# A change to a kernel

A Trainium2 kernel in Tile. Each change is traced through the code before it is run; then its result is given, and at the end why.

## The inputs

From the reference program:

~~~python
D_MODEL = 1024
BATCH = 1
SEQ = 256
DEPTH = 1
N_HEADS = 8
HEAD_DIM = 64
ATTN_WIDTH = N_HEADS * HEAD_DIM
MOBA_BLOCK = 256
MOBA_TOPK = 3
Q_CHUNK = 64
ROPE_THETA = 500000.0
ROT_DIM = HEAD_DIM // 4
CONV_GROUPS = 8
CONV_WIDTH = 512
CONV_K = 3
D_FF = 2816
FFN_CONV_K = 3
GATE_WIDTH = 2 * D_MODEL
IN_WIDTH = 3 * ATTN_WIDTH + 3 * CONV_WIDTH + GATE_WIDTH
DEEPNORM_ALPHA = (2.0 * DEPTH) ** 0.25
DEEPNORM_BETA = (8.0 * DEPTH) ** -0.25
LN_EPS = 1e-5
kernel_name = "hybrid_moba_shortconv_convffn_deepnorm"
_drawn_inputs = setup_inputs
def setup_inputs(seed: int = 0) -> dict:
    key = jax.random.key(seed)
    ks = jax.random.split(key, 16)
    f32 = jnp.float32
    nrm = lambda k, shape, s: jax.random.normal(k, shape, f32) * s
    return {
        "x": jax.random.normal(ks[0], (BATCH, SEQ, D_MODEL), f32),
        "positions": jnp.broadcast_to(jnp.arange(SEQ, dtype=jnp.int32), (BATCH, SEQ)),
        "w_in": nrm(ks[1], (DEPTH, D_MODEL, IN_WIDTH), D_MODEL ** -0.5),
        "b_gate": nrm(ks[2], (DEPTH, GATE_WIDTH), 0.1),
        "w_attn_out": nrm(ks[3], (DEPTH, ATTN_WIDTH, D_MODEL), ATTN_WIDTH ** -0.5),
        "conv_w_mix": nrm(ks[4], (DEPTH, CONV_K, CONV_WIDTH), CONV_K ** -0.5),
        "w_conv_out": nrm(ks[5], (DEPTH, CONV_WIDTH, D_MODEL), CONV_WIDTH ** -0.5),
        "w_o": nrm(ks[6], (DEPTH, D_MODEL, D_MODEL), DEEPNORM_BETA * D_MODEL ** -0.5),
        "ln1_g": 1.0 + nrm(ks[7], (DEPTH, D_MODEL), 0.02),
        "ln1_b": nrm(ks[8], (DEPTH, D_MODEL), 0.02),
        "w_up": nrm(ks[9], (DEPTH, D_MODEL, 2 * D_FF), D_MODEL ** -0.5),
        "conv_w_ffn": nrm(ks[10], (DEPTH, FFN_CONV_K, 2 * D_FF), FFN_CONV_K ** -0.5),
        "w_down": nrm(ks[11], (DEPTH, D_FF, D_MODEL), DEEPNORM_BETA * D_FF ** -0.5),
        "ln2_g": 1.0 + nrm(ks[12], (DEPTH, D_MODEL), 0.02),
        "ln2_b": nrm(ks[13], (DEPTH, D_MODEL), 0.02),
    }
def setup_inputs(seed=0):
    import zlib
    import numpy as np
    out = dict(_drawn_inputs(seed))
    spreads = {}
    factors = {'b_gate': 5.188, 'ln1_g': 2.749, 'ln1_b': 2.867, 'ln2_g': 2.891, 'ln2_b': 2.747}
    for name, (base, spread) in spreads.items():
        noise = np.random.default_rng([zlib.crc32(name.encode()), seed]).standard_normal(out[name].shape)
        drawn = base * np.exp(spread * noise) if base else spread * noise
        out[name] = __import__('jax').numpy.asarray(drawn.astype(out[name].dtype))
    for name, factor in factors.items():
        out[name] = (out[name] * factor).astype(out[name].dtype)
    return out
~~~

## The kernel

This version passes the check below. Parts that the changes do not touch are left out, as marked.

~~~python
import math
from contextlib import ExitStack
import concourse.bass as bass
import concourse.tile as tile
from concourse import mybir
from concourse._compat import with_exitstack
F32 = mybir.dt.float32
F32R = mybir.dt.float32r
BF16 = mybir.dt.bfloat16
I32 = mybir.dt.int32
U16 = mybir.dt.uint16
AF = mybir.ActivationFunctionType
ALU = mybir.AluOpType
P = 128
S = 256
D = 1024
KT = D // P
H = 8
HD = 64
AW = 512
CW = 512
DFF = 2816
NP = DFF // P
ALPHA = 2.0 ** 0.25
EPS = 1e-5
SCALE = 1.0 / math.sqrt(HD)
NEG = -1e30
INV_FREQ = [1.0, 0.1939227432012558, 0.03760603070259094, 0.007292664609849453,
            0.0014142135623842478, 0.00027424818836152554, 5.318295734468848e-05,
            1.0313385246263351e-05]
TWO_PI = 6.283185307179586
PI_LO = 3.1415925
MAGIC = 12582912.0
def two_pi_parts(n, bits):
    parts, rest = [], TWO_PI
    for _ in range(n):
        e = math.floor(math.log2(rest))
        q = 2.0 ** (e - bits + 1)
        c = math.floor(rest / q) * q
        parts.append(c)
        rest -= c
    parts.append(rest)
    return parts
CHUNK = 2048
PIECES = {0: (0, 512, 1280, 1792), 1: (0, 768, 1792)}
OFF_B, OFF_C, OFF_H, OFF_G = 3 * AW, 3 * AW + CW, 3 * AW + 2 * CW, 3 * AW + 3 * CW
TAIL = 8
LAST = 4
ROW_BLOCKS = 9
def plan():
    chunks, units, first = [], [], {}
    def chunk(*us):
        c, off = len(chunks), 0
        chunks.append([])
        for k, n, blocks in us:
            chunks[c].append(len(units))
            units.append((c, off, k, n, blocks))
            off += k * n
        assert off <= CHUNK
    def mark(name):
        first[name] = len(units)
    def cols(w, c0):
        chunk(*[(8, P, [(w, 0, 8, c0 + u * P, c0 + (u + 1) * P)]) for u in range(2)])
    def rows(w, k):
        chunk(*[(1, D, [(w, k + u, k + u + 1, 0, D)]) for u in range(2)])
    mark("qkv")
# ... lines 67 to 104 left out
def transfers(chunks, units):
    out, at = [], 0
    for c, us in enumerate(chunks):
        end = units[us[-1]][1] + units[us[-1]][2] * units[us[-1]][3]
        cuts = PIECES.get(c, (0, end))
        assert cuts[-1] == end
        out.append([])
        for a, b in zip(cuts, cuts[1:]):
            out[c].append((a, b, at))
            at += P * (b - a)
    return out
@with_exitstack
def layer_kernel(ctx: ExitStack, tc: tile.TileContext, x, wpack, cpack, ln1_g, ln1_b, ln2_g, ln2_b, out):
    nc = tc.nc
    cst = ctx.enter_context(tc.tile_pool(name="cst", bufs=1))
    big = ctx.enter_context(tc.tile_pool(name="big", bufs=1))
    wp = ctx.enter_context(tc.tile_pool(name="wp", bufs=1))
    tmp = ctx.enter_context(tc.tile_pool(name="tmp", bufs=1))
    psum = ctx.enter_context(tc.tile_pool(name="psum", bufs=4, space=bass.MemoryType.PSUM))
    single = ExitStack()
    ps_pool = single.enter_context(tc.tile_pool(name="qk", bufs=2, space=bass.MemoryType.PSUM))
    ctx.enter_context(tc.manual_schedule())
    def acc_bank(name):
        return psum.tile([P, 512], F32, tag="acc", name=name)
    def ps_bank(name):
        return ps_pool.tile([P, 512], F32, tag="ps", name=name)
    def scratch(shape, name, bufs=None, tag="scr"):
        return tmp.tile(shape, F32, tag=tag, name=name, bufs=bufs or 6)
    halves = None
    xr = None
    RAW_BUFS, HL_BUFS = 3, 9
    RAW_HOMES = {3: "d8", 4: "e8", 5: "rows", 6: "x"}
    EARLY = RAW_BUFS + len(RAW_HOMES)
    chunks, plan_units, U = plan()
    blocks = transfers(chunks, plan_units)
    units = [dict(chunk=c, off=off, shape=(k, n), h=None, l=None) for c, off, k, n, _ in plan_units]
    raws = []
    XR_CHUNK = 26
    def issue_dma(c):
        nonlocal xr
        while len(raws) <= c and len(raws) < len(chunks):
            i = len(raws)
            if i in RAW_HOMES:
                t = big.tile([P, CHUNK], F32, tag=RAW_HOMES[i], name=f"raw{i}")
            else:
                t = wp.tile([P, CHUNK], F32, tag="raw", name=f"raw{i}", bufs=RAW_BUFS)
            raws.append(t)
            for a, b, off in blocks[i]:
                nc.sync.dma_start(t[:, a:b], wpack[off:off + P * (b - a)].rearrange("(p n) -> p n", p=P))
            if i == XR_CHUNK:
                xr = big.tile([P, 2, D], F32, tag="x", name="xr")
                nc.sync.dma_start(xr, x[0].rearrange("(t p) d -> p t d", p=P))
    LAST_UNITS = [U[("dn", i // 2)] + i % 2 for i in range(NP - LAST, NP)]
    rowsum = cst.tile([P, LAST], F32, name="rowsum")
    unread = []
    def alloc(u, part, tag):
        k, n = units[u]["shape"]
        units[u][part] = wp.tile([P, k, n], F32R, tag=tag, name=f"{tag}{u}", bufs=HL_BUFS)
    def split_start(u):
        issue_dma(units[u]["chunk"] + RAW_BUFS - 1)
        alloc(u, "h", "wh")
        alloc(u, "l", "wl")
        return units[u]["h"], units[u]["l"]
    def split_h(u):
        issue_dma(units[u]["chunk"] + RAW_BUFS - 1)
        alloc(u, "h", "wh")
        nc.scalar.activation(units[u]["h"], raw_of(u), AF.Copy)
        if u in LAST_UNITS:
            j = LAST_UNITS.index(u)
            if j == 0:
                unread.append(big.tile([P, LAST, 512], F32, tag="x", name="unread"))
            nc.scalar.activation(unread[0][:, j], raw_of(u)[:, 0, 512:D], AF.Copy, accum_out=rowsum[:, j:j + 1])
    def split_l(u):
        alloc(u, "l", "wl")
        nc.vector.tensor_tensor(units[u]["l"], raw_of(u), units[u]["h"].bitcast(F32), op=ALU.subtract)
    def raw_of(u):
        un = units[u]
        k, n = un["shape"]
        return raws[un["chunk"]][:, un["off"]:un["off"] + k * n].rearrange("p (k n) -> p k n", k=k)
    def split_part(u, k0, k1, eng=None):
        un = units[u]
        hl_split(un["h"][:, k0:k1], un["l"][:, k0:k1], raw_of(u)[:, k0:k1], eng)
    def split(u, eng=None):
        if u < len(units) and units[u]["h"] is None:
            split_start(u)
            split_part(u, 0, units[u]["shape"][0], eng)
        elif u < len(units) and units[u]["l"] is None:
            split_l(u)
    def low(l, src, h):
        nc.vector.tensor_tensor(l, src, h.bitcast(F32), op=ALU.subtract)
    def hl_split(h, l, src, eng=None):
        nc.scalar.activation(h, src, AF.Copy)
        (eng or nc.vector).tensor_tensor(l, src, h.bitcast(F32), op=ALU.subtract)
    ident = cst.tile([P, P], F32, name="ident")
# ... lines 199 to 203 left out
    def warm_up(n):
        some = nc.const_aps.tensor(1.0, (P, P), BF16)
        for i in range(n):
            nc.tensor.matmul(warm[:, 0:P], some, some, start=True, stop=True)
    warm_up(31)
    mask = cst.tile([P, 384], F32, name="mask")
# ... lines 210 to 215 left out
    MASK = [mask[:, 0:128], mask[:, 128:384]]
    PCOL = [slice(0, 128), slice(128, 384)]
    neghalf = cst.tile([P, 1], F32, name="neghalf")
    nc.gpsimd.memset(neghalf, -0.5)
    neghalf2 = cst.tile([P, 1], F32, name="neghalf2")
    ones32 = cst.tile([P, 2], F32, name="ones32")
    nc.gpsimd.memset(ones32, 1.0)
    ones = cst.tile([P, 2], F32R, name="ones")
    invf = cst.tile([P, 8], F32, name="invf")
    for i, f in enumerate(INV_FREQ):
        nc.gpsimd.memset(invf[:, i:i + 1], f)
    consts = cst.tile([P, 162], F32, name="consts")
    nc.sync.dma_start(consts, cpack)
    posi = consts[:, 160:162].bitcast(I32)
    xT = big.tile([P, KT, 2, S], F32R, tag="xT", name="xT")
    xh, xl = xT[:, :, 0], xT[:, :, 1]
    def w_ffn(tap, j):
        return consts[:, tap * 44 + j:tap * 44 + j + 1]
    def bias_gate(j):
        return consts[:, 132 + j:133 + j]
    def w_mix(tap, j):
        return consts[:, 148 + tap * 4 + j:149 + tap * 4 + j]
    cs = cst.tile([P, 2, 2, 8], F32, name="cs")
    RT = {}
    def rope_tables(part):
# ... lines 241 to 251 left out
        posf = cst.tile([P, 2], F32, name="posf")
        nc.vector.tensor_copy(posf, posi)
        ang = cst.tile([P, 2, 8], F32, name="ang")
        nc.vector.tensor_tensor(ang, posf[:, :, None].to_broadcast([P, 2, 8]),
                                invf[:, None, :].to_broadcast([P, 2, 8]), op=ALU.mult)
        n = RT["n"] = cst.tile([P, 2, 2, 8], F32, name="nrev")
        r = RT["r"] = cst.tile([P, 2, 2, 8], F32, name="rrem")
# ... lines 259 to 263 left out
    def mm3(o, ah, al, bh, bl, start, stop):
        nc.tensor.matmul(o, ah, bh, start=start, stop=False)
        nc.tensor.matmul(o, ah, bl, start=False, stop=False)
        nc.tensor.matmul(o, al, bh, start=False, stop=stop)
    def unit_rows(u, k0, banks, ah, al, first, last, ts=(0, 1)):
        un = units[u]
        nk = un["shape"][0]
        for t in ts:
            for k in range(nk):
                mm3(banks[t], ah[:, k0 + k, t * P:(t + 1) * P], al[:, k0 + k, t * P:(t + 1) * P],
                    un["h"][:, k, :], un["l"][:, k, :], first and k == 0, last and k == nk - 1)
    def cols_wide(u, bank, b, n0=0):
        un = units[u]
        for k in range(un["h"].shape[1]):
            nc.tensor.matmul(bank, un["h"][:, k, n0:n0 + P], b[:, k].rearrange("p a s -> p (a s)"), start=k == 0, stop=False)
    def cols_narrow(u, bank, b, n0=0):
        un = units[u]
        nk = un["l"].shape[1]
        for k in range(nk):
            nc.tensor.matmul(bank[:, 0:S], un["l"][:, k, n0:n0 + P], b[:, k, 0], start=False, stop=k == nk - 1)
    def cols_pair(u, second, banks, b):
        cols_wide(u, banks[-1], b)
        if second:
            cols_narrow(u - 1, banks[0], b)
            cols_narrow(u, banks[1], b)
    LA = 4
    QK = [ps_pool.tile([P, 2, AW], F32, tag="qk", name=f"qk{t}") for t in range(2)]
    qkH = qkHT = None
    qkT = big.tile([P, 2, 2, KT, P], F32R, tag="b16", name="qkT")
    vpt = big.tile([P, 3584], F32R, tag="c16", name="vpt")
    vp = vpt[:, 0:2048].rearrange("p (t g n) -> p t g n", t=2, g=4)
    PT = vpt[:, 2048:3584].rearrange("p (a j n) -> p a j n", a=2, j=2)
    aT = yT = None
    def qk_plain(t, m):
        nonlocal qkH
        if qkH is None:
            qkH = big.tile([P, 2, 2, 2 * AW], U16, tag="rows", name="qkH")
        src = QK[t][:, m].bitcast(U16).rearrange("p (h d w) -> p w h d", d=HD, w=2)
        dst = qkH[:, t].rearrange("p w (m h d) -> p w m h d", m=2, d=HD)
        nc.scalar.activation(dst[:, :, m, :, 16:HD], src[:, :, :, 16:HD], AF.Copy)
    def rope(t):
        xv = QK[t].rearrange("p a (h d) -> p (a h) d", d=HD)[:, :, 0:16].rearrange("p h (i f) -> p h i f", i=2)
        a = scratch([P, 16, 2, 8], f"ra{t}")
        b = scratch([P, 16, 2, 8], f"rb{t}")
        co = cs[:, 0, t][:, None, None, :].to_broadcast([P, 16, 2, 8])
        si = cs[:, 1, t][:, None, None, :].to_broadcast([P, 16, 2, 8])
        nc.vector.tensor_tensor(a, xv, co, op=ALU.mult)
        nc.vector.tensor_tensor(b, xv, si, op=ALU.mult)
        nc.vector.tensor_tensor(a[:, :, 0, :], a[:, :, 0, :], b[:, :, 1, :], op=ALU.subtract)
        nc.vector.tensor_tensor(a[:, :, 1, :], a[:, :, 1, :], b[:, :, 0, :], op=ALU.add)
        dst = qkH[:, t].rearrange("p w (h d) -> p w h d", d=HD)[:, :, :, 0:16]
        nc.vector.tensor_copy(dst, a.rearrange("p h i f -> p (h i f)").bitcast(U16).rearrange("p (h d w) -> p w h d", d=16, w=2))
    def qk_transpose(t):
        nonlocal qkHT
        if qkHT is None:
            qkHT = big.tile([P, 2, 16, P], U16, tag="x", name="qkHT")
        nc.sync.dma_start_transpose(qkHT[:, t], qkH[:, t].rearrange("p w n -> p (w n)"))
    QW = {}
    def qk_words(e, t):
        w = QW[e, t] = scratch([P, 2, S], f"qw{e}{t}", tag="pr", bufs=2)
        src = qkHT[:, t].rearrange("p (w m g) q -> p w m (g q)", w=2, m=2)[:, :, :, e * 256:(e + 1) * 256]
        dst = w.rearrange("p m n -> p (m n)").bitcast(U16)
        if STEPS["qwE"][2 * e + t]:
            nc.vector.tensor_copy(dst.rearrange("p (m n w) -> p w m n", m=2, w=2), src)
        else:
            nc.scalar.activation(dst.rearrange("p (m n w) -> p m n w", m=2, w=2), src.rearrange("p w m n -> p m n w"), AF.Copy)
    def qk_part(a, e, t):
        return qkT[:, a, t].rearrange("p (m g) q -> p m (g q)", m=2)[:, :, e * 256:(e + 1) * 256]
    def qk_h(e, t):
        nc.scalar.activation(qk_part(0, e, t), QW[e, t], AF.Copy)
    def qk_l(e, t):
        low(qk_part(1, e, t), QW[e, t], qk_part(0, e, t))
    SB, SM, PR = {}, {}, {}
# ... lines 337 to 349 left out
    def masked(p):
        st = tmp.tile([P, 16], F32, tag="st", name=f"st{p}", bufs=4)
        if p == 2:
            SM["late"] = big.tile([P, 2, 2, 384], F32, tag="rows", name="sm23")
# ... lines 354 to 362 left out
    def exps(p):
        sm, st = SM[p]
        for t in range(2):
            for j in range(2):
                i = 2 * t + j
                nc.scalar.activation(sm[:, j, PCOL[t]], sm[:, j, PCOL[t]], AF.Exp, bias=st[:, 4 + i:5 + i],
                                     accum_out=st[:, 8 + i:9 + i])
        PR[p] = (sm, st)
    def normalize(p):
        pr, st = PR[p]
        nc.vector.reciprocal(st[:, 12:16], st[:, 8:12])
        for t in range(2):
            for j in range(2):
                i = 2 * t + j
                nc.vector.tensor_scalar(pr[:, j, PCOL[t]], pr[:, j, PCOL[t]], st[:, 12 + i:13 + i], None, op0=ALU.mult)
    def words(p):
        return PR[p][0].rearrange("p j n -> p (j n)").bitcast(U16).rearrange("p (n h) -> p h n", h=2)
    def probs_halves(p):
        nonlocal halves
        if p == 0:
            halves = big.tile([P, 2, 1536], U16, tag="x", name="halves")
        nc.vector.tensor_copy(halves[:, 0].rearrange("p (h n) -> p h n", h=2), words(p))
    def probs_T(p):
        nc.sync.dma_start_transpose(halves[:, 1].rearrange("p (m q) -> p m q", q=P), halves[:, 0])
    def probs_words(p):
        src = halves[:, 1].rearrange("p (h n) -> p h n", h=2)
        if STEPS["wE"][p]:
            nc.vector.tensor_copy(words(p), src)
        else:
            nc.scalar.activation(words(p).rearrange("p h n -> p n h"), src.rearrange("p h n -> p n h"), AF.Copy)
    def probs_h(p):
        nc.scalar.activation(PT[:, 0], PR[p][0], AF.Copy)
    def probs_l(p):
        low(PT[:, 1], PR[p][0], PT[:, 0])
    def attend(p):
        o = PR[p, "o"] = ps_bank(f"av{p}").rearrange("p (j s) -> p j s", j=2)
        for j in range(2):
            js = slice(j * P, (j + 1) * P)
            for a in range(2):
                nc.tensor.matmul(o[:, j], vp[:, 0, p, js], PT[:, a, j, 0:256], start=a == 0, stop=False)
            for a in range(2):
                nc.tensor.matmul(o[:, j, P:S], vp[:, 1, p, js], PT[:, a, j, 256:384], start=False, stop=a == 1)
    def attend_out(p):
        c = PR[p, "c"] = scratch([P, 2, S], f"ac{p}")
        nc.scalar.activation(c[0:HD], PR[p, "o"][HD:P], AF.Copy)
    def attend_sum(p):
        c, o = PR[p, "c"], PR[p, "o"]
        nc.vector.tensor_tensor(c[HD:P, 0], o[0:HD, 1], c[0:HD, 1], op=ALU.add)
        nc.vector.tensor_tensor(c[0:HD, 0], o[0:HD, 0], c[0:HD, 0], op=ALU.add)
    def attend_h(p):
        nonlocal aT
        if aT is None:
            aT = big.tile([P, 4, 2, S], F32R, tag="d8", name="aT")
        nc.scalar.activation(aT[:, p, 0, :], PR[p, "c"][:, 0], AF.Copy)
    def attend_l(p):
        low(aT[:, p, 1, :], PR[p, "c"][:, 0], aT[:, p, 0, :])
    beside = {}
    def at(u, part, f, *a):
        beside.setdefault(u, {}).setdefault(part, []).append((f, a))
    def at_once(u, part, f, *a):
        beside.setdefault(u, {}).setdefault(part, []).insert(0, (f, a))
    done = {"h": 0, "l": 0}
    SPLIT_LAST = U[("up", 0)]
    def slot(u, products=None):
        if products:
            products()
        mine = beside.pop(u, {})
        for f, a in mine.get("pe", []) + mine.get("act", []):
            f(*a)
        ahead = AHEAD[u - C0] if 0 <= u - C0 < len(AHEAD) else (LA + 1, LA)
        while done["h"] <= min(u + ahead[0], SPLIT_LAST):
            if units[done["h"]]["h"] is None:
                split_h(done["h"])
            done["h"] += 1
        for f, a in mine.get("act2", []) + mine.get("first", []):
            f(*a)
        while done["l"] <= min(u + ahead[1], SPLIT_LAST):
            if units[done["l"]]["l"] is None:
                split_l(done["l"])
            done["l"] += 1
        for f, a in mine.get("dve", []):
            f(*a)
    def v_parts(t):
        o = vp[:, t].rearrange("p g (a d) -> p g a d", d=HD)
        return o[:, :, 0:4:2], o[:, :, 1:4:2], banks[2][t].rearrange("p (g j d) -> p g j d", g=4, j=2)
    def evac_v():
        for t in range(2):
            h, _, b = v_parts(t)
            nc.scalar.activation(h, b, AF.Copy)
    def v_low(t):
        h, l, b = v_parts(t)
        low(l, b, h)
    def open_ps():
        nonlocal ps_pool
        single.close()
        ps_pool = single.enter_context(tc.tile_pool(name="ps", bufs=4, space=bass.MemoryType.PSUM))
    C0 = U[OFF_H]
    STEPS = dict(vl=[3, 0],
# ... lines 461 to 495 left out
    AHEAD = list(zip(STEPS["lah"], STEPS["lal"]))
    def on(engine, step, f, *a):
        u, part = divmod(step, 2)
        at(C0 + u, (("act", "act2"), ("first", "dve"))[engine][part], f, *a)
    for t in range(2):
        at(C0, "first", rope, t)
        at(C0, "first", qk_transpose, t)
    for t in range(2):
        on(1, STEPS["vl"][t], v_low, t)
    at(C0 + 2, "first", open_ps)
    for i in range(4):
        on(STEPS["qwE"][i], STEPS["qw"][i], qk_words, i // 2, i % 2)
# ... lines 508 to 525 left out
    def x_split(k):
        issue_dma(max(k + RAW_BUFS - 1, min(k, RAW_BUFS) + EARLY - 1))
        if k == 1:
            nc.vector.tensor_copy(xh[:, k, :], raws[k][:, 0:S])
            low(xl[:, k, :], raws[k][:, 0:S], xh[:, k, :])
        else:
            hl_split(xh[:, k, :], xl[:, k, :], raws[k][:, 0:S])
    def qkv_split(k):
        if k < KT:
            x_split(k)
            u = U["qkv"] + 3 * k + 1
            if k < 3:
                split_start(u)
                split_part(u, 0, 1)
                split_part(u, 1, 2)
            split(u)
            split(u + 1)
    def qkv_weights(k, m):
        ua, ub = (units[U["qkv"] + 3 * k + 1 + e] for e in range(2))
        return (ub["h"][:, 0, :], ub["l"][:, 0, :]) if m == 2 else (ua["h"][:, m, :], ua["l"][:, m, :])
    banks = [[QK[t][:, m] for t in range(2)] for m in range(2)] + [[acc_bank(f"v{t}") for t in range(2)]]
    def qkv_passes(k, m, ts, ps):
        wh, wl = qkv_weights(k, m)
        for t in ts:
            for p in ps:
                nc.tensor.matmul(banks[m][t], (xl if p == 2 else xh)[:, k, t * P:(t + 1) * P], wl if p == 1 else wh,
                                 start=k == 0 and p == 0, stop=k == KT - 1 and p == 2)
    def low_last(k, m):
        for p in (0, 2, 1):
            qkv_passes(k, m, (0, 1), (p,))
    w0, wh0, wl0 = (a[:, 0] for a in (raw_of(1), *split_start(1)))
    def first_q(c, ps):
        cc = slice(c * 256, c * 256 + 256)
        for p in ps:
            for t in range(2):
                nc.tensor.matmul(banks[0][t][:, cc], (xl if p == 2 else xh)[:, 0, t * P:(t + 1) * P],
                                 (wl0 if p == 1 else wh0)[:, cc], start=c == 0 and p == 0, stop=False)
    issue_dma(EARLY - 1)
    nc.scalar.activation(xh[:, 0, :], raws[0][:, 0:S], AF.Copy)
    nc.vector.tensor_copy(wh0[:, 0:256], w0[:, 0:256])
    nc.vector.tensor_tensor(xl[:, 0, :], raws[0][:, 0:S], xh[:, 0, :].bitcast(F32), op=ALU.subtract)
    first_q(0, (0, 2))
    low(wl0[:, 0:256], w0[:, 0:256], wh0[:, 0:256])
    first_q(0, (1,))
    hl_split(wh0[:, 256:512], wl0[:, 256:512], w0[:, 256:512])
    first_q(1, (0, 2, 1))
    split_part(1, 1, 2)
    low_last(0, 1)
    w2, h2, l2 = (a[:, 0] for a in (raw_of(2), *split_start(2)))
    nc.scalar.activation(h2[:, 0:256], w2[:, 0:256], AF.Copy)
    nc.vector.tensor_copy(h2[:, 256:512], w2[:, 256:512])
    low(l2, w2, h2)
# ... lines 578 to 580 left out
    for k in range(1, KT):
        for m in range(3):
            if KT - 3 <= k < KT - 1 and m < 2:
                split(C0 + 2 * (k - KT + 3) + m)
            if k == 1:
# ... lines 586 to 588 left out
            elif m < 2:
# ... lines 590 to 592 left out
                qkv_passes(k, 2, (m,), (0, 1, 2))
            else:
                evac_v()
        qkv_split(k + 2)
        if 2 <= k <= 4:
            rope_tables(k - 2)
    done["h"] = done["l"] = C0 + 4
    CB = {}
    z16 = big.tile([P, 4096], U16, tag="e8", name="z16")
    b16 = big.tile([P, 4096], U16, tag="d8", name="b16")
    def planes(a):
        return a.rearrange("p (w n) -> p w n", w=2)
    def h_copy(t):
        CB["z", t] = scratch([P, 512], f"cz{t}")
        nc.scalar.activation(CB["z", t], CB["h"][t], AF.Copy)
    def z_mul(t):
        nc.vector.tensor_tensor(CB["z", t], CB["c"][t], CB["z", t], op=ALU.mult)
    def z_halves(t):
        dst, src = planes(z16[:, t * 1024:(t + 1) * 1024]), CB["z", t].bitcast(U16).rearrange("p (n w) -> p w n", w=2)
        if STEPS["zhE"][t]:
            nc.vector.tensor_copy(dst, src)
        else:
            nc.scalar.activation(dst, src, AF.Copy)
    def turn(t, a):
        nc.sync.dma_start_transpose(a[:, 2048:].rearrange("p (m t q) -> p m t q", t=2, q=P)[:, :, t], a[:, t * 1024:(t + 1) * 1024])
    def turned(a, pr):
        return planes(a[:, 2048:])[:, :, pr * 512:(pr + 1) * 512].rearrange("p w (e s) -> p w e s", e=2)
    def join(eng, dst, src):
        if eng:
            nc.vector.tensor_copy(dst, src)
        else:
            nc.scalar.activation(dst.rearrange("p w e s -> p e s w"), src.rearrange("p w e s -> p e s w"), AF.Copy)
    def conv1(pr):
        z = CB["z", "T", pr] = scratch([P, 2, S + 2], f"z{pr}", tag="z", bufs=1)
        nc.vector.memset(z[:, :, 0:2], 0.0)
        dst = z.rearrange("p e s -> p (e s)").bitcast(U16).rearrange("p (e s w) -> p w e s", e=2, w=2)[:, :, :, 2:S + 2]
        join(STEPS["c1E"][pr], dst, turned(z16, pr))
    def b_halves(t):
        nc.scalar.activation(planes(b16[:, t * 1024:(t + 1) * 1024]), CB["b"][t].bitcast(U16).rearrange("p (n w) -> p w n", w=2), AF.Copy)
        turn(t, b16)
    def b_words(pr):
        CB["b", pr] = scratch([P, 2, S], f"cb{pr}")
        dst = CB["b", pr].rearrange("p e s -> p (e s)").bitcast(U16).rearrange("p (e s w) -> p w e s", e=2, w=2)
        join(STEPS["bjE"][pr], dst, turned(b16, pr))
    def conv2_act(pr, e):
        if e == 0:
            CB["t", pr] = scratch([P, 2, S], f"ct{pr}")
        nc.scalar.activation(CB["t", pr][:, e], CB["z", "T", pr][:, e, 2:S + 2], AF.Copy, scale=w_mix(2, 2 * pr + e))
    def conv2_dve(pr, e):
        z, t = CB["z", "T", pr], CB["t", pr]
        for tap in (1, 0):
            nc.vector.scalar_tensor_tensor(t[:, e], z[:, e, tap:S + tap], w_mix(tap, 2 * pr + e), t[:, e],
                                           op0=ALU.mult, op1=ALU.add)
    def conv3(pr):
        t = CB["t", pr]
        nc.vector.tensor_tensor(t, CB["b", pr], t, op=ALU.mult)
    def conv4_act(pr):
        nonlocal yT
        if yT is None:
            yT = big.tile([P, 4, 2, S], F32R, tag="e8", name="yT")
        nc.scalar.activation(yT[:, 2 * pr:2 * pr + 2, 0, :], CB["t", pr], AF.Copy)
    def conv4_dve(pr):
        low(yT[:, 2 * pr:2 * pr + 2, 1, :], CB["t", pr], yT[:, 2 * pr:2 * pr + 2, 0, :])
# ... lines 656 to 670 left out
    GB = {}
    gates = None
    def gate_sum_act(j):
        g = GB["s", j] = scratch([P, S], f"gs{j}", tag="gs", bufs=3)
        nc.scalar.activation(g, GB[j][:, S:2 * S], AF.Copy)
    def gate_part(j):
        return gates[:, j % 8, j // 8, :]
    def gate_sum_dve(j):
        nonlocal gates
        if gates is None:
            gates = big.tile([P, 8, 2, S], F32, tag="b16", name="gates")
        nc.vector.tensor_tensor(gate_part(j), GB.pop(j)[:, 0:S], GB.pop(("s", j)), op=ALU.add)
    def gate(j):
        nc.scalar.activation(gate_part(j), gate_part(j), AF.Sigmoid, bias=bias_gate(j))
# ... lines 685 to 688 left out
    for j in range(16):
        on(0, STEPS["sg"][j], gate, j)
    def two_units(u, names, home=acc_bank):
        banks = []
        for e in range(2):
            banks.append(home(names[e]))
            slot(u + e, lambda: cols_pair(u + e, e == 1, banks, xT))
        return banks
    for nm, off in (("h", OFF_H), ("c", OFF_C), ("b", OFF_B)):
        CB[nm] = [acc_bank(f"{nm}{t}") for t in range(2)]
        for v in range(4):
            slot(U[off] + v, lambda: unit_rows(U[off] + v, 2 * v, CB[nm], xh, xl, v == 0, v == 3))
    for j in range(0, 16, 2):
        GB[j], GB[j + 1] = two_units(U[("g", 0)] + j, [f"g{j + e}" for e in range(2)], ps_bank if j in STEPS["ps"] else acc_bank)
    mT = big.tile([P, 2, KT, S], F32R, tag="c16", name="mT")
    single.close()
    pairs = ctx.enter_context(tc.tile_pool(name="pairs", bufs=2, space=bass.MemoryType.PSUM))
    def ps_pair(name):
        return pairs.tile([P, 2, 512], F32, tag="pair", name=name)
    M = {}
    def mix_act(i):
        t = M["t", i] = scratch([P, 2, S], f"m{i}")
        nc.scalar.activation(t, M[i][:, :, S:2 * S], AF.Copy)
    def mix_sum(i):
        t = M["t", i]
        nc.vector.tensor_tensor(t, M.pop(i)[:, :, 0:S], t, op=ALU.add)
    def mix_dve(i):
        t = M["t", i]
        nc.vector.tensor_tensor(t, gates[:, i], t, op=ALU.mult)
        nc.gpsimd.tensor_tensor(t[:, 0], t[:, 0], t[:, 1], op=ALU.add)
    def mix_h(i):
        nc.scalar.activation(mT[:, 0, i, :], M["t", i][:, 0], AF.Copy)
    def mix_l(i):
        low(mT[:, 1, i, :], M.pop(("t", i))[:, 0], mT[:, 0, i, :])
    Y0 = U[("ao", 0)]
    def mixed(i):
        M[i] = ps_pair(f"y{i}")
        half, e, n0 = i // 4, i // 2 % 2, i % 2 * P
        parts = [(U[("co", half)] + e, M[i][:, 1], yT, n0), (U[("ao", half)] + e, M[i][:, 0], aT, n0)]
        if i == 0:
            for part in parts:
                cols_wide(*part)
                cols_narrow(*part)
        else:
            for f in (cols_wide, cols_narrow):
                for part in parts:
                    f(*part)
    for i in range(8):
        at(Y0 + i + 1, "act", mix_act, i)
        at(Y0 + i + 1, "first" if i else "dve", mix_sum, i)
        at(Y0 + i + 1, "dve", mix_dve, i)
    for i in range(8):
# ... lines 741 to 744 left out
    ln1 = big.tile([P, 2, D], F32, tag="d8", name="ln1")
    for i, g in enumerate((ln1_g, ln1_b)):
        nc.gpsimd.dma_start(ln1[:, i, :], bass.AP(tensor=g.tensor, offset=g.offset, ap=[[0, P], [1, D]]))
    def norm_stats(r, stats, pieces):
        mv = tmp.tile([P, 4], F32, tag="mv", name="mv", bufs=4)
        nc.vector.bn_aggr(mv[:, 0:2], stats[:, 0:pieces, :])
        nc.gpsimd.tensor_tensor(mv[:, 3:4], mv[:, 1:2], neghalf, op=ALU.pow)
        return mv
    def norm_apply(o, r, mv, g, b):
        nc.vector.scalar_tensor_tensor(o, r, mv[:, 0:1], g, op0=ALU.subtract, op1=ALU.mult)
        nc.vector.scalar_tensor_tensor(o, o, mv[:, 3:4], b, op0=ALU.mult, op1=ALU.add)
    x1 = big.tile([P, 2, D], F32, tag="rows", name="x1")
    x1T = big.tile([P, KT, 2, S], F32R, tag="xT", name="x1T")
    def with_eps(stats):
        nc.vector.tensor_scalar(stats[:, 0, 2:3], stats[:, 0, 2:3], EPS * D, None, op0=ALU.add)
    def residual(t, nh, bank, res, r, stats, piece, c0, c1):
        nc.vector.scalar_tensor_tensor(r[:, c0:c1], res[:, t, c0:c1], ALPHA, bank[:, c0 - nh * 512:c1 - nh * 512],
                                       op0=ALU.mult, op1=ALU.add)
        nc.vector.bn_stats(stats[:, piece, :], r[:, c0:c1])
        if piece == 0:
            with_eps(stats)
    def norm1(t, r, stats):
        mv = norm_stats(r, stats, 2)
        for c in range(2):
            cc = slice(c * 512, (c + 1) * 512)
            norm_apply(x1[:, t, cc], r[:, cc], mv, ln1[:, 0, cc], ln1[:, 1, cc])
    def wo_rows(k, t, banks, nhs=(0, 1)):
        un = units[U["wo"] + k]
        for nh in nhs:
            mm3(banks[nh], mT[:, 0, k, t * P:(t + 1) * P], mT[:, 1, k, t * P:(t + 1) * P],
                un["h"][:, 0, nh * 512:(nh + 1) * 512], un["l"][:, 0, nh * 512:(nh + 1) * 512], k == 0, k == 7)
    r1 = [xr[:, t] for t in range(2)]
    st1 = [tmp.tile([P, 4, 6], F32, tag="stats", name=f"stats{t}", bufs=2) for t in range(2)]
    banks = [acc_bank(f"o0{nh}") for nh in range(2)]
    for k in range(8):
        slot(U["wo"] + k, lambda: wo_rows(k, 0, banks))
    for nh in range(2):
        residual(0, nh, banks[nh], xr, r1[0], st1[0], nh, nh * 512, nh * 512 + 512)
    norm1(0, r1[0], st1[0])
    nc.scalar.activation(neghalf2, neghalf, AF.Silu)
    nc.scalar.activation(ones, ones32, AF.Copy)
    banks = [acc_bank(f"o1{nh}") for nh in range(2)]
    for k in range(4):
        wo_rows(k, 1, banks)
        if k < 3:
            split(U[("up", 0)] + 1 + k)
    for k in range(4, 8):
        wo_rows(k, 1, banks, (0,))
    def x1_transpose(t, cs=(0, 1)):
        for c in cs:
            b = acc_bank(f"x1t{t}{c}")
            for j in range(4):
                nc.tensor.transpose(b[:, j * P:(j + 1) * P], x1[:, t, (4 * c + j) * P:(4 * c + j + 1) * P], ident)
            hl_split(x1T[:, 4 * c:4 * c + 4, 0, t * P:(t + 1) * P], x1T[:, 4 * c:4 * c + 4, 1, t * P:(t + 1) * P],
                     b.rearrange("p (j t) -> p j t", j=4))
    ln2 = big.tile([P, 2, D], F32, tag="e8", name="ln2")
    for i, g in enumerate((ln2_g, ln2_b)):
        nc.gpsimd.dma_start(ln2[:, i, :], bass.AP(tensor=g.tensor, offset=g.offset, ap=[[0, P], [1, D]]))
    FT = {}
    PB = {}
    def f_tile(i):
        g = i // 8
        if g not in FT:
            FT[g] = big.tile([P, 8, 2, S], F32R, tag=("b16", "c16", "b16")[g], name=f"f{g}")
        return FT[g][:, i % 8]
    def ffn0_act(i):
        PB["b", i] = scratch([P, 2, S], f"fb{i}")
        nc.scalar.activation(PB["b", i], PB[i][:, :, S:2 * S], AF.Copy)
    def ffn0_dve(i):
        both = PB.pop(("b", i))
        nc.vector.tensor_tensor(both, PB[i][:, :, 0:S], both, op=ALU.add)
        PB[i] = both.rearrange("p a t -> p (a t)")
    def ffn1_act(i):
        PB["c", i] = [scratch([P, S], f"fc{i}_{a}", tag="fc", bufs=4) for a in range(2)]
        for a, j in ((0, i), (1, NP + i)):
            nc.scalar.activation(PB["c", i][a], PB[i][:, a * S:(a + 1) * S], AF.Copy, scale=w_ffn(2, j))
    def ffn1_dve(i):
        pb = PB[i]
        for a, j in ((0, i), (1, NP + i)):
            c = PB["c", i][a]
            nc.vector.scalar_tensor_tensor(c[:, 1:S], pb[:, a * S:a * S + S - 1], w_ffn(1, j), c[:, 1:S],
                                           op0=ALU.mult, op1=ALU.add)
            nc.vector.scalar_tensor_tensor(c[:, 2:S], pb[:, a * S:a * S + S - 2], w_ffn(0, j), c[:, 2:S],
                                           op0=ALU.mult, op1=ALU.add)
    def ffn2_act(i):
        PB["s", i] = scratch([P, S], f"fs{i}")
        nc.scalar.activation(PB["s", i], PB["c", i][0], AF.Silu)
    def ffn2_dve(i):
        PB["f", i] = scratch([P, S], f"ff{i}")
        nc.vector.tensor_tensor(PB["f", i], PB.pop(("s", i)), PB.pop(("c", i))[1], op=ALU.mult)
    def ffn3_act(i):
        nc.scalar.activation(f_tile(i)[:, 0, :], PB["f", i], AF.Copy)
    def ffn3_dve(i):
        ft = f_tile(i)
        nc.vector.tensor_tensor(ft[:, 1, :], PB.pop(("f", i)), ft[:, 0, :].bitcast(F32), op=ALU.subtract)
    UT = {}
    def rows_halves(c, t):
        if c not in UT:
            UT[c] = big.tile([P, 4096], U16, tag="d8", name=f"up16_{c}")
        half = UT[c][:, t * 1024:(t + 1) * 1024]
        nc.scalar.activation(half.rearrange("p (w n) -> p w n", w=2),
                             PB["rows", c][t].bitcast(U16).rearrange("p (n w) -> p w n", w=2), AF.Copy)
        turned = UT[c][:, 2048:4096].rearrange("p (m t q) -> p m t q", t=2, q=P)
        nc.sync.dma_start_transpose(turned[:, :, t], half)
    def rows_words(c, i, eng):
        PB[2 * c + i] = scratch([P, 512], f"pb{2 * c + i}")
        src = UT[c][:, 2048:4096].rearrange("p (w i n) -> p i w n", w=2, i=2)[:, i]
        if eng:
            nc.vector.tensor_copy(PB[2 * c + i].bitcast(U16).rearrange("p (n w) -> p w n", w=2), src)
        else:
            nc.scalar.activation(PB[2 * c + i].bitcast(U16).rearrange("p (n w) -> p n w", w=2), src.rearrange("p w n -> p n w"),
                                 AF.Copy)
    def nothing(*_):
        pass
    def words_act(i):
        if JOIN[i] == 0:
            rows_words(i // 2, i % 2, 0)
    def words_dve(i):
        if JOIN[i] == 1:
            rows_words(i // 2, i % 2, 1)
    def rows_act(c):
        for t in range(2):
            rows_halves(c, t)
    JOIN = {i: 1 for i in range(2 * ROW_BLOCKS)}
    FFN = ((ffn0_act, ffn0_dve), (ffn1_act, ffn1_dve), (ffn2_act, ffn2_dve), (ffn3_act, ffn3_dve),
           (rows_act, nothing), (words_act, words_dve))
    residual(1, 0, banks[0], xr, r1[1], st1[1], 0, 0, 512)
    x1_transpose(0)
    for k in range(4, 8):
        wo_rows(k, 1, banks, (1,))
    residual(1, 1, banks[1], xr, r1[1], st1[1], 1, 512, 1024)
    norm1(1, r1[1], st1[1])
    u0 = U[("up", 0)]
    def block_rows(c, v, t, bank):
        unit_rows(U[("up", c)] + v, 2 * v, {t: bank}, x1T[:, :, 0], x1T[:, :, 1], v == 0, v == 3, ts=(t,))
    def up0_rows(t):
        bank = acc_bank("up0_1") if t else ps_pair("up0_0")[:, 0]
        for v in range(4):
            if t == 0 and v == 3:
                x1_transpose(1, (0,))
            block_rows(0, v, t, bank)
        return bank
    issue_dma(units[u0 + 4]["chunk"] + RAW_BUFS - 1)
    PB["rows", 0] = [up0_rows(0)]
    x1_transpose(1, (1,))
    rows_halves(0, 0)
    for v in range(4, 8):
        split(u0 + v)
    PB["rows", 0].append(up0_rows(1))
    rows_halves(0, 1)
    dacc = [[acc_bank(f"d{t}{nh}") for nh in range(2)] for t in range(2)]
    def down(i, ts=(0, 1), nhs=(0, 1)):
        un = units[U[("dn", i // 2)] + i % 2]
        ft = f_tile(i)
        for t in ts:
            for nh in nhs:
                mm3(dacc[t][nh], ft[:, 0, t * P:(t + 1) * P], ft[:, 1, t * P:(t + 1) * P],
                    un["h"][:, 0, nh * 512:(nh + 1) * 512], un["l"][:, 0, nh * 512:(nh + 1) * 512],
                    i == 0, i == (NP - 1 if t == 0 else NP - LAST - 1 if nh else NP - TAIL - 1))
    def down_on(i, bank, c0, c1):
        un = units[U[("dn", i // 2)] + i % 2]
        ft = f_tile(i)
        for a, w in ((0, "h"), (0, "l"), (1, "h")):
            nc.tensor.matmul(bank, ft[:, a, P:2 * P], un[w][:, 0, c0:c1], start=False, stop=a == 1 and i == NP - 1,
                             skip_group_check=True)
    seq = []
    for c in range(1, NP // 2):
        down_units = [("d", d, U[("dn", d // 2)] + d % 2) for d in (2 * c - 4, 2 * c - 3) if 0 <= d < NP - TAIL]
        if c < ROW_BLOCKS:
            seq.extend([("u", (c, v), U[("up", c)] + v) for v in range(4)])
            seq.extend(down_units)
        else:
            for e in range(2):
                seq.extend([("g", 2 * c + e, U[("up", c)] + e), ("v", 2 * c + e, U[("up", c)] + 2 + e)])
                seq.extend(down_units[e:e + 1])
    tail_from = len(seq)
    for d in range(NP - TAIL, NP):
        seq.append(("t", d, U[("dn", d // 2)] + d % 2))
    steps = {}
    def step(k, *stages):
        steps.setdefault(k, []).extend(stages)
    def tile_steps(k, i):
        for st in (1, 2, 3):
            step(k + st, (st, i))
    for k, (kind, i, u) in enumerate(seq):
        if kind == "u" and i[1] == 3:
            step(k, (4, i[0]))
            for e in range(2):
                step(k + 3 + e, (5, 2 * i[0] + e))
                tile_steps(k + 3 + e, 2 * i[0] + e)
        elif kind == "v":
            step(k, (0, i))
            tile_steps(k, i)
    for i in range(2):
        step(1 + i, (5, i))
        tile_steps(1 + i, i)
    done = {"h": u0 + 8 - seq[0][2], "l": u0 + 8 - seq[0][2]}
    def slot(k, stages):
        for st, i in stages:
            FFN[st][0](i)
        la = LA if k < 20 else LA + 1
        while done["h"] < min(len(seq), k + la + 2):
            split_h(seq[done["h"]][2])
            done["h"] += 1
        while done["l"] < min(len(seq), k + la + 1):
            split_l(seq[done["l"]][2])
            done["l"] += 1
        for st, i in stages:
            FFN[st][1](i)
    for k, (kind, i, u) in enumerate(seq[:tail_from]):
        if kind == "u":
            c, v = i
            if v == 0:
                pair = ps_pair(f"u{c}")
                PB["rows", c] = [pair[:, t] for t in range(2)]
            for t in range(2):
                block_rows(c, v, t, pair[:, t])
        elif kind == "g":
            pair, first_unit = ps_pair(f"pb{i}"), u
            cols_wide(u, pair[:, 0], x1T)
        elif kind == "v":
            cols_wide(u, pair[:, 1], x1T)
            cols_narrow(first_unit, pair[:, 0], x1T)
            cols_narrow(u, pair[:, 1], x1T)
            PB[i] = pair
        else:
            down(i)
        slot(k, steps.pop(k, []))
    late = {NP - 4: (0,), NP - 3: (0,), NP - 2: (0,), NP - 1: ()}
    for k in range(TAIL):
        i = NP - TAIL + k
        if k < TAIL - LAST:
            down(i, (0,))
            down(i, (1,), (1,))
        else:
            down(i, (0,), late[i])
        slot(tail_from + k, steps.pop(tail_from + k, []))
    for i, nh in ((NP - 4, 1), (NP - 3, 1), (NP - 1, 0), (NP - 2, 1), (NP - 1, 1)):
        down(i, (0,), (nh,))
    assert not steps
    sums = tmp.tile([P, 8], F32, tag="sums", name="sums", bufs=1)
    def seed(c, o, bank, cc):
        nc.vector.scalar_tensor_tensor(o, x1[:, 1, cc], ALPHA, bank, op0=ALU.mult, op1=ALU.add,
                                       accum_out=sums[:, c:c + 1] if c else None)
    cols3 = (slice(0, 512), slice(512, 768), slice(768, D))
    seed(0, dacc[1][0], dacc[1][0], cols3[0])
    pairs = [ps_pair(f"e{c}") for c in range(2)]
    tail_banks = (dacc[1][0], *(pair[:, 0, 0:256] for pair in pairs))
    fs = big.tile([P, LAST, 2, P], F32, tag="d8", name="fs")
    for j in range(LAST):
        nc.scalar.activation(fs[:, j], f_tile(NP - LAST + j)[:, :, P:2 * P].bitcast(F32), AF.Copy, scale=rowsum[:, j:j + 1])
    def fs_add(a, b):
        nc.gpsimd.tensor_tensor(a, a, b, op=ALU.add)
# ... lines 998 to 1001 left out
    fsr = big.tile([P, 2, P], F32R, tag="xT", name="fsr")
    for c in (1, 2):
        seed(c, tail_banks[c], dacc[1][1][:, 256 * c - 256:256 * c], cols3[c])
    r0 = x1[:, 0]
    stats = tmp.tile([P, 4, 6], F32, tag="stats", name="rstats", bufs=2)
    for nh in range(2):
        residual(0, nh, dacc[0][nh], x1, r0, stats, nh, nh * 512, nh * 512 + 512)
    mv = norm_stats(r0, stats, 2)
    hl_split(fsr[:, 0], fsr[:, 1], fs[:, 0, 0])
    nc.vector.tensor_tensor(sums[:, 3:4], sums[:, 1:2], sums[:, 2:3], op=ALU.add)
    for c in range(2):
        cc = slice(c * 512, (c + 1) * 512)
        norm_apply(r0[:, cc], r0[:, cc], mv, ln2[:, 0, cc], ln2[:, 1, cc])
        for a in range(0, P, P // 2):
            nc.sync.dma_start(out[0, a:a + P // 2, cc], r0[a:a + P // 2, cc])
    mean = acc_bank("mean")
    for i in range(NP - TAIL, NP):
        down_on(i, tail_banks[0], 0, 512)
        if i == NP - 2:
            for part_hl in range(2):
                nc.tensor.matmul(mean[:, 0:2], fsr[:, part_hl], ones, start=part_hl == 0, stop=part_hl == 1)
    for c in (1, 2):
        for i in range(NP - LAST, NP):
            down_on(i, tail_banks[c], cols3[c].start, cols3[c].stop)
    nc.vector.tensor_scalar(sums[:, 5:6], mean[:, 0:1], sums[:, 3:4], -1.0 / D, op0=ALU.add, op1=ALU.mult)
    res = wp.tile([P, CHUNK], F32, tag="raw", name="res", bufs=RAW_BUFS)
    stats = tmp.tile([P, 4, 6], F32, tag="stats", name="rstats1", bufs=2)
    mv = tmp.tile([P, 4], F32, tag="mv", name="mv", bufs=4)
    def scaled(c):
        nc.vector.scalar_tensor_tensor(res[:, cols3[c]], tail_banks[c], sums[:, 4:5], ln2[:, 0, cols3[c]],
                                       op0=ALU.add, op1=ALU.mult)
    for piece, bank in enumerate((tail_banks[0][:, 0:256], tail_banks[0][:, 256:512], *tail_banks[1:])):
        nc.vector.bn_stats(stats[:, piece, :], bank)
        if piece == 1:
            nc.vector.bn_aggr(mv[:, 0:2], stats[:, 0:2, :])
            nc.vector.tensor_scalar(sums[:, 4:5], mv[:, 0:1], -512.0 / D, sums[:, 5:6], op0=ALU.mult, op1=ALU.add)
            with_eps(stats)
        if piece in (1, 2):
            scaled(piece - 1)
    nc.vector.bn_aggr(mv[:, 0:2], stats)
    nc.gpsimd.tensor_tensor(mv[:, 3:4], mv[:, 1:2], neghalf, op=ALU.pow)
    scaled(2)
    for cc in (slice(0, 256), slice(256, 640), slice(640, D)):
        nc.vector.scalar_tensor_tensor(res[:, cc], res[:, cc], mv[:, 3:4], ln2[:, 1, cc], op0=ALU.mult, op1=ALU.add)
        nc.sync.dma_start(out[0, P:2 * P, cc], res[:, cc])
_INS = ['x', 'ln1_g', 'ln1_b', 'ln2_g', 'ln2_b']
def packed(inputs):
# ... lines 1049 to 1052 left out
    chunks, units, _ = plan()
    rows = np.zeros((len(chunks), P, CHUNK), np.float32)
    for c, off, k, n, blocks in units:
        for w, k0, k1, c0, c1 in blocks:
            m = (k1 - k0) * (c1 - c0)
            rows[c, :, off:off + m] = mats[w][k0 * P:k1 * P, c0:c1].reshape(k1 - k0, P, c1 - c0).transpose(1, 0, 2).reshape(P, m)
            off += m
    wpack = np.concatenate([rows[c, :, a:b].ravel() for c, cuts in enumerate(transfers(chunks, units)) for a, b, _ in cuts])
    cpack = np.concatenate([f["conv_w_ffn"][0].reshape(3, 2 * NP, P).transpose(2, 0, 1).reshape(P, 6 * NP),
                            f["b_gate"][0].reshape(16, P).T,
                            f["conv_w_mix"][0].reshape(3, 4, P).transpose(2, 0, 1).reshape(P, 12),
                            f["positions"][0].astype(np.int32).reshape(2, P).T.copy().view(np.float32)], axis=1)
    return dict(wpack=wpack, cpack=np.ascontiguousarray(cpack))
def kernel(**inputs):
    import numpy as np
# ... lines 1068 to 1071 left out
    for name, a in {**{n: np.ascontiguousarray(inputs[n]) for n in _INS}, **packed(inputs)}.items():
        arrays[f"in_{name}"] = a
        aps[name] = nc.dram_tensor(f"in_{name}", a.shape, mybir.dt.from_np(a.dtype), kind="ExternalInput").ap()
    o = nc.dram_tensor("out_0", (1, S, D), F32, kind="ExternalOutput").ap()
    with tile.TileContext(nc) as tc:
        layer_kernel(tc, *(aps[n] for n in ("x", "wpack", "cpack", "ln1_g", "ln1_b", "ln2_g", "ln2_b")), o)
    r = run_bass_kernel_spmd(nc, [arrays], core_ids=[0])
    return r.results[0]["out_0"]
~~~

## The check

Each version is built for the chip and then run in the instruction-level simulator with its race detector on. The run must end, and the outputs must be finite and agree with the reference within bounds. A version can fail by a data race, a semaphore race, a deadlock, NaN or inf, wrong values, a read of memory that it has not written, or a refusal by the build. The simulator fills memory that was never written with NaN and refuses most reads of bytes that still belong to an earlier tile. Tile gives a tile its slot at its first write; tiles of one tag take their slots in the order in which the code first writes them, while other ready work may be reordered; a deadlock over slots is found when the kernel is built.

## Change 1, to the kernel above

~~~diff
--- before.py
+++ after.py
@@ -840,7 +840,7 @@
     UT = {}
     def rows_halves(c, t):
         if c not in UT:
-            UT[c] = big.tile([P, 4096], U16, tag="d8", name=f"up16_{c}")
+            UT[c] = big.tile([P, 4096], U16, tag="d8" if c else "x", name=f"up16_{c}")
         half = UT[c][:, t * 1024:(t + 1) * 1024]
         nc.scalar.activation(half.rearrange("p (w n) -> p w n", w=2),
                              PB["rows", c][t].bitcast(U16).rearrange("p (n w) -> p w n", w=2), AF.Copy)
@@ -873,25 +873,61 @@
     for k in range(4, 8):
         wo_rows(k, 1, banks, (1,))
     residual(1, 1, banks[1], xr, r1[1], st1[1], 1, 512, 1024)
-    norm1(1, r1[1], st1[1])
     u0 = U[("up", 0)]
+    def high(u):
+        alloc(u, "h", "wh")
+        nc.scalar.activation(units[u]["h"], raw_of(u), AF.Copy)
+    issue_dma(units[u0 + 4]["chunk"] + RAW_BUFS - 1)
+    for v in range(4, 7):
+        high(u0 + v)
+    x1w = big.tile([P, 3, D], F32, tag="c16", name="x1w")
+    x1H, x1HT = (x1w[:, i].bitcast(U16).rearrange("p (c n) -> p c n", c=2) for i in range(2))
+    mv = norm_stats(r1[1], st1[1], 2)
+    for c in range(2):
+        cc = slice(c * 512, (c + 1) * 512)
+        norm_apply(x1[:, 1, cc], r1[1][:, cc], mv, ln1[:, 0, cc], ln1[:, 1, cc])
+        nc.scalar.activation(x1H[:, c].rearrange("p (w n) -> p w n", w=2),
+                             x1[:, 1, cc].bitcast(U16).rearrange("p (n w) -> p w n", w=2), AF.Copy)
+        nc.sync.dma_start_transpose(x1HT[:, c].rearrange("p (m q) -> p m q", q=P), x1H[:, c])
+    high(u0 + 7)
+    for v in range(4, 8):
+        split_l(u0 + v)
+    def x1_words(c):
+        w32 = x1w[:, 2, c * 512:(c + 1) * 512]
+        if (1, 1)[c]:
+            nc.scalar.activation(w32.bitcast(U16).rearrange("p (n w) -> p n w", w=2),
+                                 x1HT[:, c].rearrange("p (w n) -> p n w", w=2), AF.Copy)
+        else:
+            nc.vector.tensor_copy(w32.bitcast(U16).rearrange("p (n w) -> p w n", w=2),
+                                  x1HT[:, c].rearrange("p (w n) -> p w n", w=2))
+        hl_split(x1T[:, 4 * c:4 * c + 4, 0, P:2 * P], x1T[:, 4 * c:4 * c + 4, 1, P:2 * P],
+                 w32.rearrange("p (j t) -> p j t", j=4))
     def block_rows(c, v, t, bank):
         unit_rows(U[("up", c)] + v, 2 * v, {t: bank}, x1T[:, :, 0], x1T[:, :, 1], v == 0, v == 3, ts=(t,))
-    def up0_rows(t):
-        bank = acc_bank("up0_1") if t else ps_pair("up0_0")[:, 0]
+    first = [ps_pair(f"u{c}") for c in range(2)]
+    for c in range(2):
+        PB["rows", c] = [first[c][:, t] for t in range(2)]
+    for v in range(4):
+        block_rows(0, v, 0, first[0][:, 0])
+    rows_halves(0, 0)
+    for part in ("h", "l"):
         for v in range(4):
-            if t == 0 and v == 3:
-                x1_transpose(1, (0,))
-            block_rows(0, v, t, bank)
-        return bank
-    issue_dma(units[u0 + 4]["chunk"] + RAW_BUFS - 1)
-    PB["rows", 0] = [up0_rows(0)]
-    x1_transpose(1, (1,))
-    rows_halves(0, 0)
-    for v in range(4, 8):
+            un = units[u0 + 4 + v]
+            for k in range(2):
+                for row in (0, 1) if part == "h" else (0,):
+                    nc.tensor.matmul(first[1][:, 0], x1T[:, 2 * v + k, row, 0:P], un[part][:, k, :],
+                                     start=part == "h" and v == k == row == 0, stop=part == "l" and v == 3 and k == 1)
+    for c in range(2):
+        x1_words(c)
+    rows_halves(1, 0)
+    for v in range(4):
+        block_rows(0, v, 1, first[0][:, 1])
+    for v in range(8, 12):
         split(u0 + v)
-    PB["rows", 0].append(up0_rows(1))
     rows_halves(0, 1)
+    for v in range(4):
+        block_rows(1, v, 1, first[1][:, 1])
+    rows_halves(1, 1)
     dacc = [[acc_bank(f"d{t}{nh}") for nh in range(2)] for t in range(2)]
     def down(i, ts=(0, 1), nhs=(0, 1)):
         un = units[U[("dn", i // 2)] + i % 2]
@@ -908,7 +944,7 @@
             nc.tensor.matmul(bank, ft[:, a, P:2 * P], un[w][:, 0, c0:c1], start=False, stop=a == 1 and i == NP - 1,
                              skip_group_check=True)
     seq = []
-    for c in range(1, NP // 2):
+    for c in range(2, NP // 2):
         down_units = [("d", d, U[("dn", d // 2)] + d % 2) for d in (2 * c - 4, 2 * c - 3) if 0 <= d < NP - TAIL]
         if c < ROW_BLOCKS:
             seq.extend([("u", (c, v), U[("up", c)] + v) for v in range(4)])
@@ -935,9 +971,9 @@
         elif kind == "v":
             step(k, (0, i))
             tile_steps(k, i)
-    for i in range(2):
-        step(1 + i, (5, i))
-        tile_steps(1 + i, i)
+    for i in range(4):
+        step(i, (5, i))
+        tile_steps(i, i)
     done = {"h": u0 + 8 - seq[0][2], "l": u0 + 8 - seq[0][2]}
     def slot(k, stages):
         for st, i in stages:
~~~

### Trace

1. The diff, hunk by hunk.
- `rows_halves`: `up16_0` moves from tag "d8" to tag "x"; all other `up16_c` stay in "d8".
- Middle hunk: `norm1(1, ...)` is inlined. `high` splits only the high parts of units u0+4..u0+7. A new tile `x1w` [P,3,D] takes tag "c16". Row tile 1 of x1 is turned by two DMA transposes instead of TensorE. Blocks 0 and 1 are both computed before the loop, in pairs `u0` and `u1`. Units u0+8..u0+11 are split early.
- `seq` starts at c=2.
- The hand-written steps become `for i in range(4): step(i, (5, i))`. The line setting `done` is unchanged.

2. `x1w` layout. `x1w[:, i]` is 1024 fp32, so 2048 U16, viewed as [P,2,1024]. For half c the ACT copy writes planes (w, n) with n=512. The transpose to `(m q)` has m = w*4+j, so `x1HT[p, w, j, q]` holds half w of `x1[q, 1, c*512+j*128+p]`. `x1_words` packs n=(j q), w back into fp32 words, and `hl_split` puts word (j, q) at `x1T[:, 4c+j, 0, P+q]`. The indices are right. U16 values pass exactly through ScalarE's fp32 (the Trainium skill gives FP32 internal compute). All bytes are written before being read.

3. Slots of `x1w`. "c16" holds `vpt`, `mT`, `x1w`, then `f1`. The last readers of `mT` are the `wo_rows(k, 1, banks, (1,))` products, which precede `residual(1, 1, ...)` and so the norm. `f1` is written from i=8, long after `x1_words`. It takes 12 KiB in a tag already holding the 16 KiB `mT`. This closes.

4. Tag "x", from `xr` on: `xr`, `up16_0`, `unread`. `xr[:, 1]` is last read by the inlined `norm_apply`, before `rows_halves(0, 0)`. `unread` comes with the last down units, after words 0 and 1. Sizes are 8 KiB each. This closes.

5. PSUM. `first` takes both slots of "pair" (two banks each), with the sums for t=0 and t=1 in separate banks. For `first[1][:, 0]`, the h pass takes rows 0 and 1 and the l pass takes row 0: xh·wh, xl·wh, xh·wl, as in `mm3`. `start` is set only when `v == k == row == 0`, and `stop` at l, v=3, k=1. `u2` reuses the `u0` slot after `rows_halves(0, 1)`. The four `dacc` banks follow `o1*` and `x1t0*`, all drained. This closes.

6. Are units u0+4..u0+7 complete? `high` allocates "h", then `split_l` allocates and writes "l" for all four before the l pass reads it. `issue_dma(units[u0 + 4]["chunk"] + RAW_BUFS - 1)` covers their raws. "wh" has 9 slots: assuming unit order wo0..wo7, 0, 1, ..., unit 4 reuses wo3 and unit 7 reuses wo6, both read by matmuls already issued. This closes.

7. Does `done` match the early splits? With four units per block, `u0 + 8 - seq[0][2]` is now 0 (before it was 4). The early `split(u0+8..u0+11)` is therefore not counted: slot 0 runs `split_h` for seq[0..5] and `split_l` for seq[0..4], and neither tests for None. Units 8..11 get a second pair of tiles with the same values. k=0 has already issued its products with the old unit 8; k=1 uses the new unit 9. The values agree.
Slots: 8', 9', 10', 11', d0 and d1 need six of the nine, and the tiles of units 3 to 8 are all freed by matmuls issued earlier. The raw of unit 8 is read again after the DMA that refills its slot was issued. That DMA waits for the second reads on ACT and DVE in slot 0, and neither waits on the sync queue beyond it: `words_act` does nothing with `JOIN` all 1, and `words_dve(0)` stands after the slot's `split_l`. So this is waste, not a cycle. The chunk order in `plan` is partly left out; two units per chunk is assumed.

8. The new steps, by hand. `seq` begins u(2,0), u(2,1), u(2,2), u(2,3), d0, d1. At k=3 the v=3 entry adds `(4, 2)`. The later loop adds `(5, i)` at slot i and stages 1, 2, 3 of tile i at slots i+1..i+3.
- slot 0: (5,0)
- slot 1: (1,0), (5,1)
- slot 2: (2,0), (1,1), (5,2)
- slot 3: (4,2), (3,0), (2,1), (1,2), (5,3)
Scratch "scr" runs pb0, pb1, fs0, ff0, pb2, fs1, ff1, pb3: ff1 reuses pb0 (last read in slot 1), and for pb3 both fs0 and pb1 are free (last read in slot 2). "fc" with 4 slots also fits.

9. Is "d8" free at slot 3? `rows_act(2)` calls `rows_halves(2, 0)`, whose first write to `up16_2` needs the only "d8" slot. That slot holds `up16_1`. Its readers are `words_dve(2)` in slot 2 and `words_dve(3)` in slot 3, through `rows_words(1, 1, 1)`. `slot` runs all `FFN[st][0]` first and all `FFN[st][1]` afterwards, so the reader of the old tile is written after the writer of the new one. Before the change words 1 stood at slot 2 and `rows_act(1)` at slot 3, which was clear.

10. A late reader alone is not a fault, as the raw DMA in step 7 shows, so the queues must be followed.
ACT in slot 3: `rows_halves(2, 0)`, `rows_halves(2, 1)`, `ffn3_act(0)`, `ffn2_act(1)`, `ffn1_act(2)`, then the splits.
DVE in slot 3: `split_l(seq[7])`, whose h was made in slot 2, then `ffn3_dve(0)`, `ffn2_dve(1)`, `ffn1_dve(2)`, `words_dve(3)`.
`ffn3_dve(0)` reads `ft[:, 0, :]`, written by `ffn3_act(0)`, which stands behind `rows_halves(2, 0)` on ACT. `rows_halves(2, 0)` waits for the release of `up16_1`, hence for `words_dve(3)`, which stands behind `ffn3_dve(0)` on DVE. The Trainium skill gives ScalarE and VectorE strict FIFO queues; with both engines in the written order, neither side can pass the other. This is a cycle.

11. Could reordering break it? The kernel enters `tc.manual_schedule()`, which points to each engine keeping the written order. If ready work were moved, `ffn3_act(0)`, `ffn2_act(1)` and `ffn1_act(2)` could go ahead of `rows_halves(2, 0)` and the cycle would vanish; that is the remaining doubt.

12. Remaining steps: `rows_act(3)` is at slot 9 and words 4 and 5 at slots 6 and 7, so later blocks are clear. d0 at k=4 finds tile 0 finished at slot 3. The new transposes all go on the sync queue, so there is no second stream.

13. Weighing: layout, PSUM groups and the other slots hold, and the repeated split is harmless. The one fault is the single "d8" slot at slot 3, where ACT and DVE wait on each other. The forecast is a deadlock over slots, found when the kernel is built.

Verdict before the run: it deadlocks (chance of passing: 9 in 100).

### Result

The version deadlocked.

~~~text
DeadlockException: Deadlock detected!
Tile up16_2_2072 (needed by I-2073, InstActivation from kernel.py::845) is waiting for a slot of tag 'd8' of pool 'big' (bufs=1); all of that tag's slots are held by up16_1_1882.
If the tiles on a line above must be live at the same time, raise bufs= for their tag or give some of them another tag.
  line 1112, in kernel: with tile.TileContext(nc) as tc:
~~~

## Trying a fix

Steps 9 and 10 found it: up16_2's first write in slot 3 needs the one "d8" slot (bufs=1), still held by up16_1 until words_dve(3), later on DVE. Moving words 3 into slot 2 puts that reader before the writer; the new for i in range(4) steps set it off.

~~~diff
--- before.py
+++ after.py
@@ -973,5 +973,5 @@
             tile_steps(k, i)
     for i in range(4):
-        step(i, (5, i))
+        step(min(i, 2), (5, i))
         tile_steps(i, i)
     done = {"h": u0 + 8 - seq[0][2], "l": u0 + 8 - seq[0][2]}
~~~

Slot 2 then writes pb2 and pb3, after both halves of up16_1 were turned before the loop. In slot 3 rows_halves(2, 0) waits only on earlier DVE work. With six "scr" slots the order becomes pb0, pb1, fs0, ff0, pb2, pb3, fs1, ff1: fs1 reuses pb0, last read in slot 1, and for ff1 both fs0 and pb1 are free, last read in slot 2. Later blocks already clear "d8". Remaining risk: a second fault hidden in the left-out lines or the repeated splits of units 8 to 11. Chance of passing: 85 in 100.

The patched version passed the check.

The pass confirms that reading `up16_1` in slot 2 breaks the cycle; the patched version was not run on a chip. The patch cures the fault for the check and gives up one slot's distance before words 3. Listing `(4, 2)` after `(1, 2)` in slot 3 is another place, not run; directly after `(3, 0)` would not do, because `ffn2_dve(1)` and `ffn1_dve(2)` also stand ahead of `words_dve(3)` and need `ffn2_act(1)` and `ffn1_act(2)`. The forecast's "waits only on earlier DVE work" is too narrow: `rows_halves(2, 0)` also needs PE's products in `PB["rows", 2]`.

## Why change 1 failed

The deciding rule, that a tile waits until its tag's single slot is released, comes from the code's `bufs=1` and the message. A wait alone is harmless; where each engine keeps the written order, as under `tc.manual_schedule()` here, it deadlocks when work ahead of the reader on its engine needs work queued behind the writer.

Before the change, words 3 and `rows_act(2)` also met, in slot 7. There the stages run `(1, 2)`, `(5, 3)`, `(4, 2)`: `ffn1_act(2)` stands before `rows_act(2)` on ACT, so nothing ahead of `words_dve(3)` on DVE waits for `rows_act(2)`.

On a chip. The build stops while the instructions are being ordered, so no program exists and nothing reaches a chip.

The trace in hindsight. The forecast before the run was right. Steps 8 to 10 decided it and hold: the slot table puts `(4, 2)` and `(5, 3)` both in slot 3, and the queues then close the cycle on "d8".

The result settles the doubt of step 11: no reordering freed the slot. The message confirms holder and waiter, but not the link through `ffn3_act(0)`, which is read from the code.

Steps 6 and 7 rested on the left-out lines of `plan` (unit and chunk order). Step 7 called the repeated split of u0+8..u0+11 waste; the patched version keeps it and passes, so it is no fault for the check.

To carry over. When a prologue absorbs one more block and the step table shifts, list for each single-slot tag the step of the old tile's last reader and of the new tile's first writer. If the reader's step is the same as the writer's or later, check whether the writer is issued on its engine ahead of work that the reader's engine needs first.
